# A change to a kernel

A Trainium2 kernel in raw Bass. Each change is traced through the code before it is run; then its result is given, and at the end why.

## The inputs

From the reference program:

~~~python
D_MODEL = 1024
BATCH = 1
SEQ = 1024
DEPTH = 1
DEC_BATCH = 8
DEC_SEQ = 1
PAST_LEN = 8192
PAGE_SIZE = 128
E_CONV = D_MODEL
E_POOL = D_MODEL
CONV_WIDTH = 31
CONV_BUF = CONV_WIDTH - 1
POOL_WINDOWS = (2, 4, 8, 16)
N_POOL_GROUPS = len(POOL_WINDOWS)
POOL_GROUP = E_POOL // N_POOL_GROUPS
POOL_BUF = max(POOL_WINDOWS) - 1
N_BRANCH = 2
D_IN = 3 * E_CONV + 2 * E_POOL + N_BRANCH * D_MODEL
RMS_EPS = 1e-6
LN_EPS = 1e-5
kernel_name = "conv_pool_gated_hybrid_step"
_drawn_inputs = setup_inputs
def setup_inputs(seed: int = 0) -> dict:
    key = jax.random.key(seed)
    ks = jax.random.split(key, 24)
    f32 = jnp.float32
    nrm = lambda k, s, sc: jax.random.normal(k, s, f32) * sc
    return {
        "x_prompt": nrm(ks[0], (BATCH, SEQ, D_MODEL), 1.0),
        "x_sample": nrm(ks[1], (DEC_BATCH, DEC_SEQ, D_MODEL), 1.0),
        "state_conv": nrm(ks[2], (DEPTH, DEC_BATCH, CONV_BUF, E_CONV), 1.0),
        "state_pool": nrm(ks[3], (DEPTH, DEC_BATCH, POOL_BUF, E_POOL), 1.0),
        "c_prompt": nrm(ks[4], (BATCH, D_MODEL), 1.0),
        "c_sample": nrm(ks[5], (DEC_BATCH, D_MODEL), 1.0),
        "w_ada": nrm(ks[6], (DEPTH, D_MODEL, 3 * D_MODEL), 0.5 * D_MODEL ** -0.5),
        "b_ada": nrm(ks[7], (DEPTH, 3 * D_MODEL), 0.01),
        "g_norm": 1.0 + nrm(ks[8], (DEPTH, D_MODEL), 0.02),
        "w_in": nrm(ks[9], (DEPTH, D_MODEL, D_IN), D_MODEL ** -0.5),
        "w_dw": nrm(ks[10], (DEPTH, CONV_WIDTH, E_CONV), CONV_WIDTH ** -0.5),
        "b_dw": nrm(ks[11], (DEPTH, E_CONV), 0.01),
        "ln_g": 1.0 + nrm(ks[12], (DEPTH, E_CONV), 0.02),
        "ln_b": nrm(ks[13], (DEPTH, E_CONV), 0.01),
        "w_a_out": nrm(ks[14], (DEPTH, E_CONV, D_MODEL), E_CONV ** -0.5),
        "w_grp": nrm(ks[15], (DEPTH, N_POOL_GROUPS, POOL_GROUP, POOL_GROUP), POOL_GROUP ** -0.5),
        "pool_scale": 1.0 + nrm(ks[16], (DEPTH, E_POOL), 0.1),
        "w_b_out": nrm(ks[17], (DEPTH, E_POOL, D_MODEL), E_POOL ** -0.5),
        "w_out": nrm(ks[18], (DEPTH, D_MODEL, D_MODEL), D_MODEL ** -0.5),
        "g_final": 1.0 + nrm(ks[19], (D_MODEL,), 0.02),
    }
def setup_inputs(seed=0):
    import zlib
    import numpy as np
    out = dict(_drawn_inputs(seed))
    spreads = {}
    factors = {'b_ada': 4.135,
     'g_norm': 2.839,
     'b_dw': 8.0,
     'ln_g': 8.0,
     'ln_b': 8.0,
     'pool_scale': 5.896,
     'g_final': 2.836}
    for name, (base, spread) in spreads.items():
        noise = np.random.default_rng([zlib.crc32(name.encode()), seed]).standard_normal(out[name].shape)
        drawn = base * np.exp(spread * noise) if base else spread * noise
        out[name] = __import__('jax').numpy.asarray(drawn.astype(out[name].dtype))
    for name, factor in factors.items():
        out[name] = (out[name] * factor).astype(out[name].dtype)
    return out
~~~

## The kernel

This version passes the check below. Parts that the changes do not touch are left out, as marked.

~~~python
from contextlib import ExitStack
import concourse.bass as bass
from concourse import mybir
F32 = mybir.dt.float32
F32R = mybir.dt.float32r
ACT = mybir.ActivationFunctionType
ALU = mybir.AluOpType
AX_X = mybir.AxisListType.X
P = 128
D = 1024
SEQ = 1024
NSAMP = 8
TOK = SEQ + NSAMP
CHUNKS = 3
CW = TOK // CHUNKS
KT = D // P
PAIRS = KT // 2
CONV_W = 31
CONV_BUF = CONV_W - 1
POOL_MAX = 16
POOL_BUF = POOL_MAX - 1
DOUBLINGS = 4
NMOD = 1 + NSAMP
ADA_CHUNK = 512
ADA_BLOCKS = ADA_CHUNK // P
QUAD = 32
QUADS = P // QUAD
TOKBS = 4
TOKB = CW // TOKBS
RMS_EPS = 1e-6
LN_EPS = 1e-5
PAIR_JOBS = [
# ... lines 33 to 37 left out
JOBS_PER_PAIR = len(PAIR_JOBS)
MAIN_PER_PAIR = sum(kind != "pool_mix" for kind, _, _ in PAIR_JOBS)
MIX_WIDTH = 2 * P
PAIR_TOTAL = PAIRS * JOBS_PER_PAIR
JOB_B = PAIR_TOTAL
JOB_A = JOB_B + KT
JOB_OUT = JOB_A + KT
JOBS = JOB_OUT + KT
W_IN_PART = {"glu_value": 0, "glu_gate": 1, "conv_z": 2, "pool_in": 3, "pool_z": 4, "merge_a": 5, "merge_b": 6}
TAPS_AT = {1: (1, 4), 2: (2, 5), 3: (0, 5), 4: (2, 5), 5: (2, 5), 6: (2, 5), 7: (2, 5), 8: (0, 1), 9: (0, 1), 10: (0, 4),
           12: (0, 6), 14: (0, 5)}
LAST_TAPS_AT = {1: (1, 5), 2: (2, 5), 3: (0, 5), 4: (2, 5), 5: (2, 5), 6: (2, 5), 7: (2, 6), 8: (0, 1), 9: (0, 1), 10: (0, 3),
                11: (0, 2), 12: (0, 6), 13: (0, 2)}
assert sum(map(sum, TAPS_AT.values())) == sum(map(sum, LAST_TAPS_AT.values())) == 2 * CONV_W
SHORT_NEXT = [i for i in range(JOBS_PER_PAIR - 1) if PAIR_JOBS[i + 1][0] == "pool_mix"]
WARM_SUMS = 10
WARM_ADA = ((0, 4), (0, 8), (0, 0), (0, 0))
WARM_TURN = (3, 9, 0, 0)
WARM_FIRST = 4
WARM_FINAL = 6
SUMS_0_AT = 5
SUMS_1_AT = 6
SPREAD_AT = 3
OUT_PARTS = [(0, 0, 4), (0, 4, KT), (1, 0, 4), (1, 4, KT), (2, 0, 2), (2, 2, 4), (2, 4, 6), (2, 6, KT)]
N_PAR = CONV_W + 2
N_POOLC = DOUBLINGS + 1 + 2 * POOL_MAX
def main_index(i):
    return sum(kind != "pool_mix" for kind, _, _ in PAIR_JOBS[:i])
def evacs(engine, i):
    return sum(e == engine for _, _, e in PAIR_JOBS[:i + 1])
ACT_EVACS = evacs("act", JOBS_PER_PAIR - 1)
DVE_EVACS = evacs("dve", JOBS_PER_PAIR - 1)
def build(nc, t):
    with ExitStack() as ctx:
        base = (nc.sbuf_base + 31) // 32 * 32
        def at(name, shape, dt, offset):
            return nc.alloc_sbuf_tensor_at(name, [P] + shape, dt, offset=offset)
        ROW = TOK * 4
# ... lines 76 to 87 left out
        def g_place(name, shape, dt):
            size = 4
            for n in shape:
                size *= n
            o = cursor[0]
            cursor[0] += (size + 31) // 32 * 32
            return at(name, shape, dt, o)
# ... lines 95 to 103 left out
        w_raw = g_place("w_raw", [2, KT * P], F32)
        w_hi = g_place("w_hi", [2, KT * P], F32R)
        w_lo = g_place("w_lo", [2, KT * P], F32R)
# ... lines 107 to 134 left out
        G_NORM, LN_G, LN_B, G_FINAL = range(4)
        ps = ctx.enter_context(nc.psum_tensor("ps", [P, 2, CHUNKS, 512], F32))
        aux = ctx.enter_context(nc.psum_tensor("aux", [P, 2, 512], F32))
        def ps_job(s):
            return ps[:, s % 2, :, 0:CW]
        ada_bank = [ps[:, 1, 0, :], ps[:, 1, 2, :], aux[:, 1, :], aux[:, 0, :]]
        def by_chunk(ap):
            return ap.rearrange("p (c t) -> p c t", c=CHUNKS)
        def cols(c):
            return slice(c * CW, (c + 1) * CW)
        def sem(name):
            return ctx.enter_context(nc.semaphore(name))
# ... lines 147 to 183 left out
        gate_ready = sem("gate_ready")
        w_hi_done = sem("w_hi_done")
        w_lo_done = sem("w_lo_done")
        pe_done = sem("pe_done")
        act_evac = sem("act_evac")
        dve_evac = sem("dve_evac")
        u_ready = sem("u_ready")
# ... lines 191 to 220 left out
        y_out_ready = sem("y_out_ready")
        dve_chain = sem("dve_chain")
        LINKS = 1 + 2 * (1 + (2 + CONV_W) + (DOUBLINGS + 2 + 1))
        block = ctx.enter_context(nc.Block())
        @block.sync
        def _(sp):
            for n in range(4):
                sp.dma_start(bf[:, 2 * n:2 * n + 2, :], t["x_t"][:, 2 * n:2 * n + 2, :]).then_inc(x_loaded[n], 16)
            for s in range(2):
                sp.dma_start(w_raw[:, s, :], t["w_main"][s]).then_inc(raw_full[s], 16)
            for q in range(4):
                if q == 1:
# ... lines 233 to 238 left out
                    sp.dma_start(ada_raw[:, q, k, :], t["w_ada"][q][:, k, :]).then_inc(ada_loaded[q][half], 16)
            sp.dma_start(par_all[:], t["par"]).then_inc(par_loaded, 16)
            sp.dma_start(poolc_all[:], t["poolc"]).then_inc(par_loaded, 16)
            with sp.Fori(0, PAIRS) as g:
                sp.wait_ge(conv_state_stored, g * 32 + 32)
                sp.wait_ge(pool_state_stored, g * 32 + 32)
                for i in range(JOBS_PER_PAIR):
                    sp.wait_ge(w_lo_done, g * JOBS_PER_PAIR + (i + 1))
                    n = (i + 2) % JOBS_PER_PAIR
                    if PAIR_JOBS[n][0] == "pool_mix":
                        sp.dma_start(w_raw[:, i % 2, 0:MIX_WIDTH],
# ... lines 250 to 269 left out
                sp.wait_ge(conv_done, g * 2 + 2)
                sp.dma_start(t["y_conv"][:, bass.ds(g * 2 + 1, 1)], conv_y[:, 1:2, :]).then_inc(y_free[1], 16)
            def load_main(s):
                sp.wait_ge(w_lo_done, s - 1)
                sp.dma_start(w_raw[:, s % 2, :], t["w_main"][s - PAIR_TOTAL + PAIRS * MAIN_PER_PAIR]).then_inc(raw_full[s % 2], 16)
            load_main(JOB_B + 2)
            for n in range(4):
# ... lines 277 to 281 left out
            load_main(JOB_B + 3)
            sp.wait_ge(pe_done, PAIR_TOTAL)
            for k in range(4):
                sp.wait_ge(stage_free[k], 16 * (PAIRS if k < 2 else 2 * PAIRS + 1))
            for n in range(4):
                rows = slice(2 * n, 2 * n + 2)
# ... lines 288 to 303 left out
            for s in range(JOB_A + 5, JOB_OUT + 3):
                load_main(s)
            sp.wait_ge(pe_done, JOB_OUT)
            sp.dma_start(hf[:, 0:2, :], t["x_t"][:, 0:2]).then_inc(xres_loaded[0], 16)
            load_main(JOB_OUT + 3)
# ... lines 309 to 317 left out
        @block.gpsimd
        def _(pool):
            nc.gpsimd.memset(c_act[:], 0.0).then_inc(c_padded, 1)
            nc.gpsimd.memset(ones[:], 1.0 / D)
            nc.gpsimd.memset(eps[:, 0:1], RMS_EPS)
            nc.gpsimd.memset(row_mean[:], 0.0)
            nc.gpsimd.memset(eps[:, 1:2], LN_EPS).then_inc(ones_ready, 1)
            pool.wait_ge(ada_done, 4)
            nc.gpsimd.memset(conv_u[:, :, 0:CONV_BUF], 0.0)
            nc.gpsimd.memset(pool_u[:, :, 0:POOL_MAX], 0.0)
            nc.gpsimd.memset(pool_s[:, :, 0:POOL_MAX], 0.0).then_inc(pads_ready, 1)
        @block.tensor
        def _(pe):
            def modulation_product(bank, k, w):
                quad = slice(k % QUADS * QUAD, (k % QUADS + 1) * QUAD)
                return nc.tensor.matmul(bank[quad, :], c_act[:, k, :], w[:, k, :], start=(k < QUADS), stop=(k >= KT - QUADS),
                                        tile_position=(0, k % QUADS * QUAD))
            def modulation_turn(bank, rows):
                for j in range(ADA_BLOCKS):
                    last = nc.tensor.matmul(bank[:, j * NMOD:(j + 1) * NMOD], rows[:, j * P:(j + 1) * P], pick[:], start=True, stop=True)
                return last
            def keep_warm(n):
                for _ in range(n):
                    nc.tensor.matmul(ps[:, 0, 0, 0:P], ones[:], ones[:], start=True, stop=True)
            def ada(q, half):
                if (q, half) == (0, 0):
                    pe.wait_ge(c_ready, 1)
                if q >= 2 and half == 0:
                    pe.wait_ge(x_std_ready, 4 - q)
                keep_warm(WARM_ADA[q][half])
                pe.wait_ge(ada_loaded[q][half], 16)
                for k in range(half * KT // 2, (half + 1) * KT // 2):
                    last = modulation_product(ada_bank[q], k, ada_raw[:, q, :, :])
                if half == 1:
                    last.then_inc(ada_done, 1)
            def turn(q):
                keep_warm(WARM_TURN[q])
                pe.wait_ge(ada_rows_ready, q + 1)
                modulation_turn(ada_bank[q], ada_rows[:, q % 2, :]).then_inc(ada_turned, 1)
            def token_sums(out, row, done):
                nc.tensor.matmul(out, ones[:], row, start=True, stop=True).then_inc(done, 1)
            pe.wait_ge(ones_ready, 1)
            pe.wait_ge(x_squared, KT - 2)
# ... lines 361 to 365 left out
            def k_step(s_par, k, w_cols, rhs_hi, rhs_lo, n_k, chunks=range(CHUNKS)):
                wh = w_hi[:, s_par, w_cols]
                wl = w_lo[:, s_par, w_cols]
                for c in chunks:
                    out = ps[:, s_par, c, 0:CW]
                    nc.tensor.matmul(out, wh, rhs_hi[:, cols(c)], start=(k == 0), stop=False)
                    nc.tensor.matmul(out, wh, rhs_lo[:, cols(c)], start=False, stop=False)
                for c in chunks:
                    last = nc.tensor.matmul(ps[:, s_par, c, 0:CW], wl, rhs_hi[:, cols(c)], start=False, stop=(k == n_k - 1))
                return last
            def h_step(i, k):
                return k_step(i % 2, k, slice(k * P, (k + 1) * P), hr[:, k, :], hr[:, KT + k, :], KT)
            def pair_job(g, i):
                kind, tile, _ = PAIR_JOBS[i]
                pe.wait_ge(w_lo_done, g * JOBS_PER_PAIR + (i + 1))
                if i < 2:
                    pe.wait_ge(act_evac, g * ACT_EVACS + (i + 1))
                elif PAIR_JOBS[i - 2][2] == "act":
                    pe.wait_ge(act_evac, g * ACT_EVACS + (2 + evacs("act", i - 2)))
                else:
                    pe.wait_ge(dve_evac, g * DVE_EVACS + evacs("dve", i - 2))
                if kind == "pool_mix":
                    if tile == 0:
                        pe.wait_ge(p_lo_done, g * 2 + 2)
                    for k in range(2):
                        last = k_step(i % 2, k, slice(k * P, (k + 1) * P), pool_p[:, k, :], pool_p[:, 2 + k, :], 2)
                else:
                    for k in range(KT):
                        last = h_step(i, k)
                last.then_inc(pe_done, 1)
            together = KT - 3
            def side_by_side(k):
                if k == 0:
                    pe.wait_ge(w_lo_done, 2)
                    pe.wait_ge(ada_mod_done, 2)
                    pe.wait_ge(x_std_ready, CHUNKS)
                pe.wait_ge(h_lo_done, k + 1)
                h_step(0, k)
                h_step(1, k)
# ... lines 405 to 433 left out
            def job(s_par, hi, lo, after_k=None, before_k=None):
                for k in range(KT):
                    if before_k:
                        before_k(k)
                    last = k_step(s_par, k, slice(k * P, (k + 1) * P), hi[k], lo[k], KT)
                    if after_k:
                        after_k(k)
                last.then_inc(pe_done, 1)
            b_hi = [gr[:, k, :] for k in range(KT)]
            b_lo = [gr[:, KT + k, :] for k in range(KT)]
            def mean_third(k):
                if k == 3:
                    pe.wait_ge(mean_ready, 1)
                    token_sums(aux[:, 0, 0:CW], row_mean[:, cols(2)], mean_done)
            def var_sums(k):
                if k == 2:
                    pe.wait_ge(y_sq_summed, KT - 1)
                    pe.wait_ge(mean_ready, CHUNKS)
                    for c in range(2):
                        token_sums(aux[:, c, 0:CW], sq_sum[:, cols(c)], y_var_done)
                if k == 4:
                    pe.wait_ge(y_std_ready, 1)
                    token_sums(aux[:, 0, 0:CW], sq_sum[:, cols(2)], y_var_done)
            def job_pairs(first, count, hi, lo):
                for s in range(first, first + count):
                    pe.wait_ge(w_lo_done, s + 1)
                    pe.wait_ge(dve_evac, PAIRS * DVE_EVACS + s - 1 - JOB_B)
                    job(s % 2, hi, lo)
            pe.wait_ge(y_summed, 2 * PAIRS)
            for c in range(2):
                token_sums(aux[:, c, 0:CW], row_mean[:, cols(c)], mean_done)
            for s in range(JOB_B, JOB_B + 4):
                pe.wait_ge(w_lo_done, s + 1)
                if s == JOB_B:
                    pe.wait_ge(dve_evac, PAIRS * DVE_EVACS)
                elif s == JOB_B + 1:
                    pe.wait_ge(act_evac, 2 + PAIRS * ACT_EVACS)
                else:
                    pe.wait_ge(dve_evac, PAIRS * DVE_EVACS + s - 1 - JOB_B)
                job(s % 2, b_hi, b_lo,
                    after_k={JOB_B: mean_third, JOB_B + 3: var_sums}.get(s),
                    before_k=(lambda k: pe.wait_ge(b_lo_done, k + 1)) if s == JOB_B else None)
            job_pairs(JOB_B + 4, 4, b_hi, b_lo)
            a_hi = [br[:, k, :] for k in range(KT)]
            a_lo = [hr[:, k, :] for k in range(KT)]
            def single(s, hi, lo, before_k=None):
                pe.wait_ge(w_lo_done, s + 1)
                pe.wait_ge(dve_evac, PAIRS * DVE_EVACS + s - 1 - JOB_B)
                job(s % 2, hi, lo, before_k=before_k)
            def gate_chunk(n):
                pe.wait_ge(gate_loaded, 16 * (n + 1))
                for k in range(KT):
                    last = modulation_product(aux[:, n, :], k, gate_raw)
                last.then_inc(gate_done, 1)
            def gate_turn(n):
                pe.wait_ge(gate_rows_ready, n + 1)
                modulation_turn(aux[:, n, :], gate_rows).then_inc(gate_turned, 1)
# ... lines 491 to 500 left out
            m_hi, m_lo = b_hi, b_lo
            single(JOB_OUT, m_hi, m_lo, before_k=lambda k: pe.wait_ge(m_lo_done, k + 1))
            job_pairs(JOB_OUT + 1, 4, m_hi, m_lo)
            single(JOB_OUT + 5, m_hi, m_lo)
            def token_columns(c, rows):
                for b in range(TOKBS):
                    for n, row in enumerate(rows):
                        t0 = c * CW + b * TOKB
                        last = nc.tensor.matmul(aux[0:TOKB, c % 2, b:b + 1], row[:, t0:t0 + TOKB], ones[:, 0:1],
                                                start=(n == 0), stop=(n == len(rows) - 1))
                last.then_inc(f_var_done, 1)
            def spread(c):
                pe.wait_ge(f_inverse_ready, c)
                for b in range(TOKBS):
                    column = tok_rstd[0:TOKB, c * TOKBS + b:c * TOKBS + b + 1]
                    last = nc.tensor.matmul(aux[:, c % 2, b * TOKB:(b + 1) * TOKB], column.broadcast_to([TOKB, P]),
                                            eye[0:TOKB, :], start=True, stop=True)
                last.then_inc(f_spread, 1)
            def last_product(c, s, after_k={}):
                if c == 0:
                    pe.wait_ge(w_lo_done, s + 1)
                    pe.wait_ge(dve_evac, PAIRS * DVE_EVACS + s - 1 - JOB_B)
                for k in range(KT):
                    last = k_step(s % 2, k, slice(k * P, (k + 1) * P), m_hi[k], m_lo[k], KT, chunks=[c])
                    if k in after_k:
                        after_k[k]()
                last.then_inc(pe_done, 1)
            def sums_0():
                pe.wait_ge(x_new_summed, 1)
                token_sums(aux[:, 0, 0:CW], sq_sum[:, cols(0)], f_var_done)
            def sums_1():
                pe.wait_ge(x_new_summed, 2)
                token_columns(1, [sq_sum])
# ... lines 534 to 543 left out
            pe.wait_ge(x_new_squared, KT - 2 + 2 * CHUNKS)
            token_columns(2, [sq_sum, bf[:, KT - 1, :]])
            spread(2)
        def weight_columns(i):
            return MIX_WIDTH if PAIR_JOBS[i % JOBS_PER_PAIR][0] == "pool_mix" else KT * P
        @block.scalar
        def _(act):
            def split_hi(slot, n, loaded):
                act.wait_ge(raw_full[slot], loaded)
                nc.scalar.activation(w_hi[:, slot, 0:n], w_raw[:, slot, 0:n], ACT.Copy).then_inc(w_hi_done, 1)
            act.dma_start(c_in[:], t["c_t"]).then_inc(c_loaded, 16)
            act.sem_inc(act_evac, 2)
            act.sem_inc(stage_free[2], 16)
            act.sem_inc(stage_free[3], 16)
# ... lines 558 to 564 left out
            def ada_out(q):
                act.wait_ge(ada_done, q + 1)
                if q >= 2:
                    act.wait_ge(ada_turned, q - 1)
                nc.scalar.activation(ada_rows[:, q % 2, :], ada_bank[q], ACT.Copy).then_inc(ada_rows_ready, 1)
            def h_hi(e):
                act.wait_ge(h_scaled, e + 1)
                nc.scalar.activation(bf[:, e, 0:SEQ], bf[:, e, 0:SEQ], ACT.Identity, bias=mod[:, e // 2, e % 2, 0:1]).then_inc(h_shifted, 1)
                act.wait_ge(h_shifted, e + 1)
                nc.scalar.activation(hr[:, e, :], bf[:, e, :], ACT.Copy).then_inc(h_hi_done, 1)
            for e in range(KT):
                act.wait_ge(x_loaded[e // 2], 16)
                nc.scalar.activation(hf[:, e, :], bf[:, e, :], ACT.Square).then_inc(x_squared, 1)
            for s in range(2):
                split_hi(s, KT * P, 16)
            for c in range(CHUNKS):
                src = ps[:, 1, 1, 0:CW] if c == 2 else aux[:, c, 0:CW]
                act.wait_ge(x_var_done, c + 1)
# ... lines 583 to 588 left out
            STAGED = {4: (0, "sig_a"), 5: (1, "sig_a"), 6: (2, "sig_b"), 7: (3, "sig_b"), 13: (2, "silu_z"), 15: (3, "silu_z")}
            def pair_step(g, i):
                kind, tile, engine = PAIR_JOBS[i]
                act.wait_ge(pe_done, g * JOBS_PER_PAIR + (i + 1))
                raw_count = g * (JOBS_PER_PAIR // 2 * 16) + 16 * ((i + 2) // 2 + 1)
                if i in SHORT_NEXT:
                    split_hi(i % 2, weight_columns(i + 2), raw_count)
                if engine == "act":
                    src = ps_job(i)
                    if kind == "glu_gate":
                        if tile == 1:
                            act.wait_ge(dve_evac, g * DVE_EVACS + 1)
                        dst, func = sig[:], ACT.Sigmoid
                    elif kind in ("merge_a", "merge_b"):
                        slot = STAGED[i][0]
                        if slot >= 2:
                            act.wait_ge(stage_free[slot], g * 32 + 16)
                        dst, func = stage[slot], ACT.Sigmoid
                    elif kind == "pool_in":
                        if tile == 0:
                            act.wait_ge(pool_state_stored, g * 32 + 32)
                        dst, func = pool_u[:, tile, POOL_MAX:POOL_MAX + TOK], ACT.Copy
                    elif kind == "pool_z":
                        act.wait_ge(stage_free[tile], g * 16 + 16)
                        dst, func = stage[tile], ACT.Silu
                    else:
                        act.wait_ge(stage_free[2 + tile], g * 32 + 32)
                        dst, func = stage[2 + tile], ACT.Silu
                    nc.scalar.activation(by_chunk(dst), src, func).then_inc(act_evac, 1)
                if i not in SHORT_NEXT:
                    split_hi(i % 2, weight_columns(i + 2), raw_count)
                if i in STAGED:
                    slot, name = STAGED[i]
                    act.wait_ge(act_evac, g * ACT_EVACS + (2 + evacs("act", i)))
                    act.dma_start(t[name][:, bass.ds(g * 2 + tile, 1)] if not isinstance(g, int) else t[name][:, 2 * g + tile:2 * g + tile + 1],
                                  stage[slot].rearrange("p (a t) -> p a t", a=1)).then_inc(stage_free[slot], 16)
                if i in (8, 9):
                    act.wait_ge(p_ready, g * 2 + (i - 7))
                    nc.scalar.activation(pool_p[:, tile, :], sig[:], ACT.Copy).then_inc(p_hi_done, 1)
            with act.Fori(0, PAIRS - 1) as g:
                for i in range(JOBS_PER_PAIR):
# ... lines 630 to 632 left out
            for e in range(KT):
                if e == 0:
                    act.wait_ge(dve_evac, PAIRS * DVE_EVACS)
                    act.wait_ge(y_free[0], 16 * (PAIRS + 1))
                    act.wait_ge(y_free[1], 16 * (PAIRS + 1))
# ... lines 638 to 640 left out
                    act.wait_ge(y_summed, 2 * PAIRS)
                nc.scalar.activation(gr[:, e, :], bf[:, e, :], ACT.Copy).then_inc(b_hi_done, 1)
            pair_step(PAIRS - 1, JOBS_PER_PAIR - 1)
            def split_for(s):
                if s + 2 < JOBS:
                    act.wait_ge(pe_done, s + 1)
                    split_hi(s % 2, KT * P, 16 * ((s + 2) // 2 + 1))
            for c in range(CHUNKS):
                act.wait_ge(mean_done, c + 1)
                nc.scalar.activation(row_mean[:, cols(c)], aux[:, c % 2, 0:CW], ACT.Copy).then_inc(mean_ready, 1)
            for e in range(KT):
                if e == 4:
# ... lines 653 to 660 left out
            def silu_y(e):
                act.wait_ge(y_normed, e + 1)
                nc.scalar.activation(bf[:, e, :], bf[:, e, :], ACT.Silu, bias=vecs[:, LN_B, e:e + 1],
                                     scale=vecs[:, LN_G, e:e + 1]).then_inc(y_silu, 1)
            silu_y(0)
            silu_y(1)
# ... lines 667 to 683 left out
            def final_square(n, m, t0, t1):
                row = hf[:, KT + m, t0:t1]
                act.wait_ge(x_new_ready, n + 1)
                nc.scalar.activation(bf[:, m, t0:t1], row, ACT.Square).then_inc(x_new_squared, 1)
                act.wait_ge(x_new_squared, n + 1)
                nc.scalar.activation(row, row, ACT.Copy, scale=vecs[:, G_FINAL, m:m + 1]).then_inc(x_new_scaled, 1)
# ... lines 690 to 702 left out
        def _(dve):
# ... lines 704 to 706 left out
            def link(ins):
                links[0] += 1
                ins.then_inc(dve_chain, 1)
                g = at_pair[0]
                dve.wait_ge(dve_chain, links[0] if g is None else g * LINKS + links[0])
            def split_lo(slot, n, count):
                dve.wait_ge(w_hi_done, count)
                v.tensor_tensor(w_lo[:, slot, 0:n], w_raw[:, slot, 0:n], w_hi[:, slot, 0:n].bitcast(F32), ALU.subtract).then_inc(w_lo_done, 1)
            def wide(ap, n):
                return ap.unsqueeze(2).broadcast_to([P, ap.shape[1], n])
# ... lines 717 to 720 left out
            def modulation(q):
                dve.wait_ge(ada_turned, q + 1)
                link(v.tensor_tensor(mod[:, q, :, :], ada_bank[q][:, 0:ADA_BLOCKS * NMOD].rearrange("p (j n) -> p j n", j=ADA_BLOCKS),
                                     wide(ada_b[:, q, :], NMOD), ALU.add))
                link(v.scalar_tensor_tensor(out=mod[:, q, 2:4, :], in0=mod[:, q, 2:4, :], scalar=1.0,
                                                in1=wide(vecs[:, G_NORM, 2 * q:2 * q + 2], NMOD), op0=ALU.add, op1=ALU.mult))
                dve.sem_inc(ada_mod_done, 1)
# ... lines 728 to 732 left out
            def h_samples(q):
                xs = bf[:, 2 * q:2 * q + 2, SEQ:TOK]
                link(v.tensor_tensor(xs, xs, mod[:, q, 2:4, 1:NMOD], ALU.mult))
                link(v.tensor_tensor(xs, xs, row_rstd[:, SEQ:TOK].unsqueeze(1).broadcast_to([P, 2, NSAMP]), ALU.mult))
                v.tensor_tensor(xs, xs, mod[:, q, 0:2, 1:NMOD], ALU.add)
            def h_tile(e):
                q, j = e // 2, e % 2
                xp = bf[:, e, 0:SEQ]
                v.scalar_tensor_tensor(out=xp, in0=xp, scalar=mod[:, q, 2 + j, 0:1], in1=row_rstd[:, 0:SEQ], op0=ALU.mult, op1=ALU.mult).then_inc(h_scaled, 1)
            def h_lo(e):
                dve.wait_ge(h_hi_done, e + 1)
                v.tensor_tensor(hr[:, KT + e, :], bf[:, e, :], hr[:, e, :].bitcast(F32), ALU.subtract).then_inc(h_lo_done, 1)
# ... lines 745 to 758 left out
            LEVELS = [pool_u, pool_s]
            def tap(x, k):
                y = conv_y[:, x, 0:SEQ]
                if k == 0:
                    return v.tensor_scalar(y, conv_u[:, x, 0:SEQ], par[:, x, 0:1], par[:, x, CONV_W:CONV_W + 1], ALU.mult, ALU.add)
                return v.scalar_tensor_tensor(out=y, in0=conv_u[:, x, k:k + SEQ], scalar=par[:, x, k:k + 1], in1=y, op0=ALU.mult, op1=ALU.add)
            def conv_samples(g, x):
                if x == 0:
                    dve.wait_ge(ext_loaded, g * 32 + 32)
                ys = conv_y[:, x, SEQ:TOK]
                link(v.tensor_tensor(prod[:], ext_conv[:, x, :, :], wide(par[:, x, 0:CONV_W], NSAMP), ALU.mult))
                link(v.tensor_reduce(ys, prod[:].rearrange("p k s -> p s k"), AX_X, ALU.add))
                v.tensor_scalar(ys, ys, par[:, x, CONV_W:CONV_W + 1], None, ALU.add)
            def taps(g, n):
                for _ in range(n):
                    x, k = divmod(tap_at[0], CONV_W)
                    if k == 0:
                        dve.wait_ge(y_free[x], g * 16 + 16)
                        conv_samples(g, x)
                    link(tap(x, k))
                    if k == CONV_W - 1:
                        v.tensor_tensor(row_mean[:], row_mean[:], conv_y[:, x, :], ALU.add).then_inc(y_summed, 1)
                        dve.sem_inc(conv_done, 1)
                    tap_at[0] += 1
            def pool_tile(g, x, split):
                u = pool_u[:, x, :]
                levels = [u, pool_s[:, 0, :], pool_s[:, 1, :], pool_s[:, 0, :], pool_s[:, 1, :]]
                for n in range(DOUBLINGS):
                    src, dst = levels[n], levels[n + 1]
                    back = 1 << n
                    link(v.scalar_tensor_tensor(out=dst[:, POOL_MAX:POOL_MAX + SEQ], in0=src[:, POOL_MAX - back:POOL_MAX + SEQ - back],
                                                scalar=poolc[:, n:n + 1], in1=src[:, POOL_MAX:POOL_MAX + SEQ], op0=ALU.mult, op1=ALU.add))
                    if n == 0:
                        split()
                full = sig[:]
                sums = levels[DOUBLINGS]
                v.scalar_tensor_tensor(out=full[:, POOL_MAX:SEQ], in0=sums[:, 2 * POOL_MAX:POOL_MAX + SEQ], scalar=poolc[:, DOUBLINGS:DOUBLINGS + 1],
                                       in1=u[:, 2 * POOL_MAX:POOL_MAX + SEQ], op0=ALU.mult, op1=ALU.subtract)
                inv = poolc[:, DOUBLINGS + 1:DOUBLINGS + 1 + POOL_MAX]
                v.tensor_tensor(full[:, 0:POOL_MAX], sums[:, POOL_MAX:2 * POOL_MAX], inv, ALU.mult)
                win = poolc[:, DOUBLINGS + 1 + POOL_MAX:N_POOLC]
                link(v.tensor_tensor(prod[:, 0:POOL_MAX, :], ext_pool[:, x, :, :], wide(win, NSAMP), ALU.mult))
                link(v.tensor_reduce(full[:, SEQ:TOK], prod[:, 0:POOL_MAX, :].rearrange("p k s -> p s k"), AX_X, ALU.add))
                v.tensor_tensor(full[:, 0:POOL_MAX], full[:, 0:POOL_MAX], u[:, POOL_MAX:2 * POOL_MAX], ALU.subtract)
                v.tensor_tensor(full[:, SEQ:TOK], full[:, SEQ:TOK], u[:, POOL_MAX + SEQ:POOL_MAX + TOK], ALU.subtract).then_inc(p_ready, 1)
            def pool_lo(g, x):
                dve.wait_ge(p_hi_done, g * 2 + (x + 1))
                link(v.tensor_tensor(pool_p[:, 2 + x, :], sig[:], pool_p[:, x, :].bitcast(F32), ALU.subtract))
                dve.sem_inc(p_lo_done, 1)
            tap_at = [0]
            def pair_step(g, i):
                kind, tile, engine = PAIR_JOBS[i]
                dve.wait_ge(pe_done, g * JOBS_PER_PAIR + (i + 1))
                if i == 0:
                    tap_at[0] = 0
                    if isinstance(g, int):
                        v.tensor_copy(par[:], par_all[:, g, :, :])
                        link(v.tensor_copy(poolc[:], poolc_all[:, g, :]))
                    else:
                        v.tensor_copy(par[:], par_all[:, bass.ds(g, 1), :, :].rearrange("p a x n -> p (a x) n"))
                        link(v.tensor_copy(poolc[:], poolc_all[:, bass.ds(g, 1), :].rearrange("p a n -> p (a n)")))
                if kind == "glu_value":
                    dve.wait_ge(act_evac, g * ACT_EVACS + (2 + evacs("act", i - 1)))
                    if tile == 0:
                        dve.wait_ge(conv_state_stored, g * 32 + 32)
                        dve.wait_ge(ext_loaded, g * 32 + 32)
                    link(v.tensor_tensor(by_chunk(conv_u[:, tile, CONV_BUF:CONV_BUF + TOK]), ps_job(i), by_chunk(sig[:]), ALU.mult))
                    dve.sem_inc(dve_evac, 1)
                    v.tensor_copy(ext_conv[:, tile, CONV_BUF, :], conv_u[:, tile, CONV_BUF + SEQ:CONV_BUF + TOK]).then_inc(u_ready, 1)
                    dve.wait_ge(u_ready, g * 4 + (tile + 1))
                if kind == "pool_mix":
                    dve.wait_ge(act_evac, g * ACT_EVACS + (2 + evacs("act", 10 + tile)))
                    e = g * 2 + tile
                    dst = bf[:, e, :] if isinstance(g, int) else bf[:, bass.ds(e, 1), :].rearrange("p a t -> p (a t)")
                    v.scalar_tensor_tensor(out=by_chunk(dst), in0=ps_job(i), scalar=par[:, tile, CONV_W + 1:CONV_W + 2],
                                           in1=by_chunk(stage[tile]), op0=ALU.mult, op1=ALU.mult).then_inc(dve_evac, 1)
                def split():
                    split_lo(i % 2, weight_columns(i + 2), g * JOBS_PER_PAIR + (i + 3))
                before, after = (LAST_TAPS_AT if isinstance(g, int) else TAPS_AT).get(i, (0, 0))
                taps(g, before)
                if i in (8, 9):
                    dve.wait_ge(act_evac, g * ACT_EVACS + (2 + evacs("act", i)))
                    if tile == 1:
                        pool_lo(g, 0)
                    v.tensor_copy(ext_pool[:, tile, POOL_BUF, :], pool_u[:, tile, POOL_MAX + SEQ:POOL_MAX + TOK]).then_inc(u_ready, 1)
                    pool_tile(g, tile, split)
                if i == 10:
                    pool_lo(g, 1)
                if i not in (8, 9):
                    split()
                taps(g, after)
            with dve.Fori(0, PAIRS - 1) as g:
                at_pair[0] = g
# ... lines 852 to 859 left out
                dve.wait_ge(b_hi_done, e + 1)
                v.tensor_tensor(gr[:, KT + e, :], bf[:, e, :], gr[:, e, :].bitcast(F32), ALU.subtract).then_inc(b_lo_done, 1)
            pair_step(PAIRS - 1, JOBS_PER_PAIR - 1)
            def split_for(s):
                if s + 2 < JOBS:
                    split_lo(s % 2, KT * P, s + 3)
            def merge_b(m):
                s = JOB_B + m
                dve.wait_ge(pe_done, s + 1)
                dve.wait_ge(sigb_loaded[m // 2], 16)
                row = hf[:, KT + m, :]
                v.tensor_tensor(by_chunk(row), ps_job(s), by_chunk(row), ALU.mult).then_inc(dve_evac, 1)
            dve.wait_ge(mean_ready, CHUNKS)
            for e in range(KT):
                dve.wait_ge(y_loaded[e // 2], 16)
                v.tensor_tensor(bf[:, e, :], bf[:, e, :], row_mean[:], ALU.subtract).then_inc(y_centred, 1)
                if e == 5:
                    merge_b(0)
                    split_for(JOB_B)
            for e in range(1, KT):
                dve.wait_ge(y_squared, e + 1)
                v.tensor_tensor(sq_sum, hf[:, 0, :] if e == 1 else sq_sum, hf[:, e, :], ALU.add).then_inc(y_sq_summed, 1)
                dve.wait_ge(y_sq_summed, e)
                if e == 4:
                    merge_b(1)
                    split_for(JOB_B + 1)
            merge_b(2)
            split_for(JOB_B + 2)
            for c in range(CHUNKS):
                dve.wait_ge(y_std_ready, c + 1)
                link(v.reciprocal(row_rstd[:, cols(c)], row_rstd[:, cols(c)]))
            for e in range(KT):
                if e == 3:
                    merge_b(3)
                    split_for(JOB_B + 3)
                last = v.tensor_tensor(bf[:, e, :], bf[:, e, :], row_rstd, ALU.mult)
                last.then_inc(y_normed, 1)
            dve.wait_ge(siluz_loaded, 16)
            dve.wait_ge(y_normed, KT)
            for e in range(KT):
                dve.wait_ge(y_silu, e + 1)
                v.tensor_tensor(full_a, bf[:, e, :], hf[:, e, :], ALU.mult).then_inc(a_full, 1)
                if e in (1, 3, 5):
                    merge_b(4 + e // 2)
                    split_for(JOB_B + 4 + e // 2)
                dve.wait_ge(a_hi_done, e + 1)
                link(v.tensor_tensor(hr[:, e, :], full_a, br[:, e, :].bitcast(F32), ALU.subtract))
                dve.sem_inc(a_lo_done, 1)
            merge_b(7)
            split_for(JOB_B + 7)
            for m in range(KT):
                s = JOB_A + m
                dve.wait_ge(pe_done, s + 1)
                dve.wait_ge(siga_loaded[min(m // 2, 1)], 16)
                t_row, m_row = gf[:, KT + m, :], hf[:, KT + m, :]
                v.tensor_tensor(by_chunk(t_row), ps_job(s), by_chunk(t_row), ALU.mult).then_inc(dve_evac, 1)
                dve.wait_ge(dve_evac, PAIRS * DVE_EVACS + s + 1 - JOB_B)
                v.tensor_tensor(m_row, t_row, m_row, ALU.add).then_inc(m_full, 1)
                split_for(s)
                dve.wait_ge(m_hi_done, m + 1)
                v.tensor_tensor(gr[:, KT + m, :], m_row, gr[:, m, :].bitcast(F32), ALU.subtract).then_inc(m_lo_done, 1)
                if m in (4, 5):
                    n = m - 4
                    dve.wait_ge(gate_turned, n + 1)
                    v.tensor_tensor(mod[:, 4 + n, :, :], aux[:, n, 0:ADA_BLOCKS * NMOD].rearrange("p (j n) -> p j n", j=ADA_BLOCKS),
                                    wide(ada_b[:, 4 + n, :], NMOD), ALU.add).then_inc(gate_ready, 1)
            def new_x(m, c0, c1):
                gate = mod[:, 4 + m // 4, m % 4, :]
                for c in range(c0, c1):
                    w = min(CW, SEQ - c * CW)
                    last = v.scalar_tensor_tensor(out=hf[:, KT + m, c * CW:c * CW + w], in0=ps[:, (JOB_OUT + m) % 2, c, 0:w],
                                                  scalar=gate[:, 0:1], in1=hf[:, m, c * CW:c * CW + w], op0=ALU.mult, op1=ALU.add)
                if c1 == CHUNKS:
                    xs = hf[:, KT + m, SEQ:TOK]
                    link(v.tensor_tensor(xs, ps[:, (JOB_OUT + m) % 2, CHUNKS - 1, CW - NSAMP:CW], gate[:, 1:NMOD], ALU.mult))
                    last = v.tensor_tensor(xs, xs, hf[:, m, SEQ:TOK], ALU.add)
                return last
            dve.wait_ge(gate_ready, 2)
            for m in range(KT - 2):
                dve.wait_ge(pe_done, JOB_OUT + m + 1)
                dve.wait_ge(xres_loaded[min(m // 2, 1)], 16)
                link(new_x(m, 0, CHUNKS))
                dve.sem_inc(dve_evac, 1)
                dve.sem_inc(x_new_ready, 1)
                split_for(JOB_OUT + m)
                if m >= 1:
                    dve.wait_ge(x_new_squared, m + 1)
                    link(v.tensor_tensor(sq_sum, bf[:, 0, :] if m == 1 else sq_sum, bf[:, m, :], ALU.add))
            def last_x(c, m):
                n = 2 * c + m - (KT - 2)
                dve.wait_ge(pe_done, JOBS - 2 + n + 1)
                new_x(m, c, c + 1).then_inc(x_new_ready, 1)
            def last_sum(c, tiles):
                for m in tiles:
                    dve.wait_ge(x_new_squared, 2 * c + m + 1)
                    ins = v.tensor_tensor(sq_sum[:, cols(c)], sq_sum[:, cols(c)], bf[:, m, cols(c)], ALU.add)
                    if m != tiles[-1]:
                        link(ins)
                ins.then_inc(x_new_summed, 1)
            def inverse(c):
                dve.wait_ge(f_std_ready, c + 1)
                column = tok_rstd[0:TOKB, c * TOKBS:(c + 1) * TOKBS]
                v.reciprocal(column, column).then_inc(f_inverse_ready, 1)
            parts = iter(OUT_PARTS)
            def norm(rstd):
                c, m0, m1 = next(parts)
                dve.wait_ge(x_new_scaled, KT + 2 * c)
                rows = hf[:, KT + m0:KT + m1, cols(c)]
                v.tensor_tensor(rows, rows, rstd.unsqueeze(1).broadcast_to([P, m1 - m0, CW]), ALU.mult).then_inc(y_out_ready, 1)
# ... lines 969 to 990 left out
def kernel(**inputs):
# ... lines 992 to 996 left out
    def channel_major(x):
        return x.T.reshape(KT, P, -1).transpose(1, 0, 2)
    def column_blocks(w, width=P):
        k, n = w.shape
        return w.reshape(k // P, P, n // width, width).transpose(2, 1, 0, 3).reshape(n // width, P, -1)
    w_in = {kind: column_blocks(a["w_in"][0][:, part * D:(part + 1) * D]) for kind, part in W_IN_PART.items()}
    main = [w_in[kind][2 * g + tile] for g in range(PAIRS) for kind, tile, _ in PAIR_JOBS if kind != "pool_mix"]
# ... lines 1004 to 1010 left out
    def column(x):
        return x.reshape(KT, P).T
# ... lines 1013 to 1021 left out
    def state(x):
        return x.transpose(2, 1, 0).reshape(KT, P, x.shape[1], NSAMP).transpose(1, 0, 2, 3)
    sent = {
# ... lines 1025 to 1027 left out
        "pick": np.tile(np.eye(QUAD, NMOD, dtype=np.float32), (QUADS, 1)),
# ... lines 1029 to 1035 left out
    t = {k: nc.dram_tensor(k, v.shape, F32, kind="ExternalInput").ap() for k, v in sent.items()}
    outs = {"y": [P, KT, TOK], "conv_p": [P, KT, CONV_BUF], "conv_s": [P, KT, CONV_BUF, NSAMP],
            "pool_p": [P, KT, POOL_BUF], "pool_s": [P, KT, POOL_BUF, NSAMP]}
    for k, shape in outs.items():
        t[k] = nc.dram_tensor(k, shape, F32, kind="ExternalOutput").ap()
    for k in ("y_conv", "sig_a", "sig_b", "silu_z"):
        t[k] = nc.dram_tensor(k, [P, KT, TOK], F32, kind="Internal").ap()
    build(nc, t)
    r = run_bass_kernel_spmd(nc, [sent], core_ids=[0]).results[0]
    def rows(x):
        return x.transpose(2, 1, 0).reshape(x.shape[2], D)
# ... lines 1047 to 1051 left out
~~~

## The check

Each version is built for the chip and then run in the instruction-level simulator with its race detector on. The run must end, and the outputs must be finite and agree with the reference within bounds. A version can fail by a data race, a semaphore race, a deadlock, NaN or inf, wrong values, a read of memory that it has not written, or a refusal by the build. The simulator fills memory that was never written with NaN and refuses most reads of bytes that still belong to an earlier tile.

## Change 1, to the kernel above

~~~diff
--- before.py
+++ after.py
@@ -184,6 +184,8 @@
         gate_ready = sem("gate_ready")
         w_hi_done = sem("w_hi_done")
         w_lo_done = sem("w_lo_done")
+        w_neg_done = sem("w_neg_done")
+        lo_landed = [sem("lo_landed0"), sem("lo_landed1")]
         pe_done = sem("pe_done")
         act_evac = sem("act_evac")
         dve_evac = sem("dve_evac")
@@ -221,6 +223,13 @@
         y_out_ready = sem("y_out_ready")
         dve_chain = sem("dve_chain")
         LINKS = 1 + 2 * (1 + (2 + CONV_W) + (DOUBLINGS + 2 + 1))
+        def wait_lo(engine, s):
+            if s < 2:
+                engine.wait_ge(w_lo_done, s + 1)
+            else:
+                engine.wait_ge(lo_landed[s % 2], 16 * (s // 2))
+        def weight_columns(i):
+            return MIX_WIDTH if PAIR_JOBS[i % JOBS_PER_PAIR][0] == "pool_mix" else KT * P
         block = ctx.enter_context(nc.Block())
         @block.sync
         def _(sp):
@@ -239,11 +248,11 @@
                     sp.dma_start(ada_raw[:, q, k, :], t["w_ada"][q][:, k, :]).then_inc(ada_loaded[q][half], 16)
             sp.dma_start(par_all[:], t["par"]).then_inc(par_loaded, 16)
             sp.dma_start(poolc_all[:], t["poolc"]).then_inc(par_loaded, 16)
-            with sp.Fori(0, PAIRS) as g:
+            for g in range(PAIRS):
                 sp.wait_ge(conv_state_stored, g * 32 + 32)
                 sp.wait_ge(pool_state_stored, g * 32 + 32)
                 for i in range(JOBS_PER_PAIR):
-                    sp.wait_ge(w_lo_done, g * JOBS_PER_PAIR + (i + 1))
+                    wait_lo(sp, g * JOBS_PER_PAIR + i)
                     n = (i + 2) % JOBS_PER_PAIR
                     if PAIR_JOBS[n][0] == "pool_mix":
                         sp.dma_start(w_raw[:, i % 2, 0:MIX_WIDTH],
@@ -270,7 +279,7 @@
                 sp.wait_ge(conv_done, g * 2 + 2)
                 sp.dma_start(t["y_conv"][:, bass.ds(g * 2 + 1, 1)], conv_y[:, 1:2, :]).then_inc(y_free[1], 16)
             def load_main(s):
-                sp.wait_ge(w_lo_done, s - 1)
+                wait_lo(sp, s - 2)
                 sp.dma_start(w_raw[:, s % 2, :], t["w_main"][s - PAIR_TOTAL + PAIRS * MAIN_PER_PAIR]).then_inc(raw_full[s % 2], 16)
             load_main(JOB_B + 2)
             for n in range(4):
@@ -326,6 +335,10 @@
             nc.gpsimd.memset(conv_u[:, :, 0:CONV_BUF], 0.0)
             nc.gpsimd.memset(pool_u[:, :, 0:POOL_MAX], 0.0)
             nc.gpsimd.memset(pool_s[:, :, 0:POOL_MAX], 0.0).then_inc(pads_ready, 1)
+            for s in range(2, JOBS):
+                n = weight_columns(s) if s < PAIR_TOTAL else KT * P
+                pool.wait_ge(w_neg_done, s - 1)
+                pool.dma_start(w_lo[:, s % 2, 0:n], w_raw[:, s % 2, 0:n], accum_op=ALU.add).then_inc(lo_landed[s % 2], 16)
         @block.tensor
         def _(pe):
             def modulation_product(bank, k, w):
@@ -377,9 +390,11 @@
                 return k_step(i % 2, k, slice(k * P, (k + 1) * P), hr[:, k, :], hr[:, KT + k, :], KT)
             def pair_job(g, i):
                 kind, tile, _ = PAIR_JOBS[i]
-                pe.wait_ge(w_lo_done, g * JOBS_PER_PAIR + (i + 1))
+                wait_lo(pe, g * JOBS_PER_PAIR + i)
                 if i < 2:
                     pe.wait_ge(act_evac, g * ACT_EVACS + (i + 1))
+                    if i == 0 and g > 0:
+                        pe.wait_ge(dve_evac, g * DVE_EVACS)
                 elif PAIR_JOBS[i - 2][2] == "act":
                     pe.wait_ge(act_evac, g * ACT_EVACS + (2 + evacs("act", i - 2)))
                 else:
@@ -456,14 +471,14 @@
                     token_sums(aux[:, 0, 0:CW], sq_sum[:, cols(2)], y_var_done)
             def job_pairs(first, count, hi, lo):
                 for s in range(first, first + count):
-                    pe.wait_ge(w_lo_done, s + 1)
+                    wait_lo(pe, s)
                     pe.wait_ge(dve_evac, PAIRS * DVE_EVACS + s - 1 - JOB_B)
                     job(s % 2, hi, lo)
             pe.wait_ge(y_summed, 2 * PAIRS)
             for c in range(2):
                 token_sums(aux[:, c, 0:CW], row_mean[:, cols(c)], mean_done)
             for s in range(JOB_B, JOB_B + 4):
-                pe.wait_ge(w_lo_done, s + 1)
+                wait_lo(pe, s)
                 if s == JOB_B:
                     pe.wait_ge(dve_evac, PAIRS * DVE_EVACS)
                 elif s == JOB_B + 1:
@@ -477,7 +492,7 @@
             a_hi = [br[:, k, :] for k in range(KT)]
             a_lo = [hr[:, k, :] for k in range(KT)]
             def single(s, hi, lo, before_k=None):
-                pe.wait_ge(w_lo_done, s + 1)
+                wait_lo(pe, s)
                 pe.wait_ge(dve_evac, PAIRS * DVE_EVACS + s - 1 - JOB_B)
                 job(s % 2, hi, lo, before_k=before_k)
             def gate_chunk(n):
@@ -518,7 +533,7 @@
                 last.then_inc(f_spread, 1)
             def last_product(c, s, after_k={}):
                 if c == 0:
-                    pe.wait_ge(w_lo_done, s + 1)
+                    wait_lo(pe, s)
                     pe.wait_ge(dve_evac, PAIRS * DVE_EVACS + s - 1 - JOB_B)
                 for k in range(KT):
                     last = k_step(s % 2, k, slice(k * P, (k + 1) * P), m_hi[k], m_lo[k], KT, chunks=[c])
@@ -544,13 +559,13 @@
             pe.wait_ge(x_new_squared, KT - 2 + 2 * CHUNKS)
             token_columns(2, [sq_sum, bf[:, KT - 1, :]])
             spread(2)
-        def weight_columns(i):
-            return MIX_WIDTH if PAIR_JOBS[i % JOBS_PER_PAIR][0] == "pool_mix" else KT * P
         @block.scalar
         def _(act):
-            def split_hi(slot, n, loaded):
+            def split_hi(slot, n, loaded, first=False):
                 act.wait_ge(raw_full[slot], loaded)
                 nc.scalar.activation(w_hi[:, slot, 0:n], w_raw[:, slot, 0:n], ACT.Copy).then_inc(w_hi_done, 1)
+                if not first:
+                    nc.scalar.activation(w_lo[:, slot, 0:n], w_raw[:, slot, 0:n], ACT.Copy, scale=-1.0).then_inc(w_neg_done, 1)
             act.dma_start(c_in[:], t["c_t"]).then_inc(c_loaded, 16)
             act.sem_inc(act_evac, 2)
             act.sem_inc(stage_free[2], 16)
@@ -576,7 +591,7 @@
                 act.wait_ge(x_loaded[e // 2], 16)
                 nc.scalar.activation(hf[:, e, :], bf[:, e, :], ACT.Square).then_inc(x_squared, 1)
             for s in range(2):
-                split_hi(s, KT * P, 16)
+                split_hi(s, KT * P, 16, first=True)
             for c in range(CHUNKS):
                 src = ps[:, 1, 1, 0:CW] if c == 2 else aux[:, c, 0:CW]
                 act.wait_ge(x_var_done, c + 1)
@@ -780,7 +795,7 @@
                         v.tensor_tensor(row_mean[:], row_mean[:], conv_y[:, x, :], ALU.add).then_inc(y_summed, 1)
                         dve.sem_inc(conv_done, 1)
                     tap_at[0] += 1
-            def pool_tile(g, x, split):
+            def pool_tile(g, x):
                 u = pool_u[:, x, :]
                 levels = [u, pool_s[:, 0, :], pool_s[:, 1, :], pool_s[:, 0, :], pool_s[:, 1, :]]
                 for n in range(DOUBLINGS):
@@ -788,8 +803,6 @@
                     back = 1 << n
                     link(v.scalar_tensor_tensor(out=dst[:, POOL_MAX:POOL_MAX + SEQ], in0=src[:, POOL_MAX - back:POOL_MAX + SEQ - back],
                                                 scalar=poolc[:, n:n + 1], in1=src[:, POOL_MAX:POOL_MAX + SEQ], op0=ALU.mult, op1=ALU.add))
-                    if n == 0:
-                        split()
                 full = sig[:]
                 sums = levels[DOUBLINGS]
                 v.scalar_tensor_tensor(out=full[:, POOL_MAX:SEQ], in0=sums[:, 2 * POOL_MAX:POOL_MAX + SEQ], scalar=poolc[:, DOUBLINGS:DOUBLINGS + 1],
@@ -832,8 +845,6 @@
                     dst = bf[:, e, :] if isinstance(g, int) else bf[:, bass.ds(e, 1), :].rearrange("p a t -> p (a t)")
                     v.scalar_tensor_tensor(out=by_chunk(dst), in0=ps_job(i), scalar=par[:, tile, CONV_W + 1:CONV_W + 2],
                                            in1=by_chunk(stage[tile]), op0=ALU.mult, op1=ALU.mult).then_inc(dve_evac, 1)
-                def split():
-                    split_lo(i % 2, weight_columns(i + 2), g * JOBS_PER_PAIR + (i + 3))
                 before, after = (LAST_TAPS_AT if isinstance(g, int) else TAPS_AT).get(i, (0, 0))
                 taps(g, before)
                 if i in (8, 9):
@@ -841,11 +852,9 @@
                     if tile == 1:
                         pool_lo(g, 0)
                     v.tensor_copy(ext_pool[:, tile, POOL_BUF, :], pool_u[:, tile, POOL_MAX + SEQ:POOL_MAX + TOK]).then_inc(u_ready, 1)
-                    pool_tile(g, tile, split)
+                    pool_tile(g, tile)
                 if i == 10:
                     pool_lo(g, 1)
-                if i not in (8, 9):
-                    split()
                 taps(g, after)
             with dve.Fori(0, PAIRS - 1) as g:
                 at_pair[0] = g
@@ -860,9 +869,6 @@
                 dve.wait_ge(b_hi_done, e + 1)
                 v.tensor_tensor(gr[:, KT + e, :], bf[:, e, :], gr[:, e, :].bitcast(F32), ALU.subtract).then_inc(b_lo_done, 1)
             pair_step(PAIRS - 1, JOBS_PER_PAIR - 1)
-            def split_for(s):
-                if s + 2 < JOBS:
-                    split_lo(s % 2, KT * P, s + 3)
             def merge_b(m):
                 s = JOB_B + m
                 dve.wait_ge(pe_done, s + 1)
@@ -875,23 +881,19 @@
                 v.tensor_tensor(bf[:, e, :], bf[:, e, :], row_mean[:], ALU.subtract).then_inc(y_centred, 1)
                 if e == 5:
                     merge_b(0)
-                    split_for(JOB_B)
             for e in range(1, KT):
                 dve.wait_ge(y_squared, e + 1)
                 v.tensor_tensor(sq_sum, hf[:, 0, :] if e == 1 else sq_sum, hf[:, e, :], ALU.add).then_inc(y_sq_summed, 1)
                 dve.wait_ge(y_sq_summed, e)
                 if e == 4:
                     merge_b(1)
-                    split_for(JOB_B + 1)
             merge_b(2)
-            split_for(JOB_B + 2)
             for c in range(CHUNKS):
                 dve.wait_ge(y_std_ready, c + 1)
                 link(v.reciprocal(row_rstd[:, cols(c)], row_rstd[:, cols(c)]))
             for e in range(KT):
                 if e == 3:
                     merge_b(3)
-                    split_for(JOB_B + 3)
                 last = v.tensor_tensor(bf[:, e, :], bf[:, e, :], row_rstd, ALU.mult)
                 last.then_inc(y_normed, 1)
             dve.wait_ge(siluz_loaded, 16)
@@ -901,12 +903,10 @@
                 v.tensor_tensor(full_a, bf[:, e, :], hf[:, e, :], ALU.mult).then_inc(a_full, 1)
                 if e in (1, 3, 5):
                     merge_b(4 + e // 2)
-                    split_for(JOB_B + 4 + e // 2)
                 dve.wait_ge(a_hi_done, e + 1)
                 link(v.tensor_tensor(hr[:, e, :], full_a, br[:, e, :].bitcast(F32), ALU.subtract))
                 dve.sem_inc(a_lo_done, 1)
             merge_b(7)
-            split_for(JOB_B + 7)
             for m in range(KT):
                 s = JOB_A + m
                 dve.wait_ge(pe_done, s + 1)
@@ -915,7 +915,6 @@
                 v.tensor_tensor(by_chunk(t_row), ps_job(s), by_chunk(t_row), ALU.mult).then_inc(dve_evac, 1)
                 dve.wait_ge(dve_evac, PAIRS * DVE_EVACS + s + 1 - JOB_B)
                 v.tensor_tensor(m_row, t_row, m_row, ALU.add).then_inc(m_full, 1)
-                split_for(s)
                 dve.wait_ge(m_hi_done, m + 1)
                 v.tensor_tensor(gr[:, KT + m, :], m_row, gr[:, m, :].bitcast(F32), ALU.subtract).then_inc(m_lo_done, 1)
                 if m in (4, 5):
@@ -941,7 +940,6 @@
                 link(new_x(m, 0, CHUNKS))
                 dve.sem_inc(dve_evac, 1)
                 dve.sem_inc(x_new_ready, 1)
-                split_for(JOB_OUT + m)
                 if m >= 1:
                     dve.wait_ge(x_new_squared, m + 1)
                     link(v.tensor_tensor(sq_sum, bf[:, 0, :] if m == 1 else sq_sum, bf[:, m, :], ALU.add))
~~~

### Trace

1. Diff inventory, in order.
- New semaphores `w_neg_done` and `lo_landed[2]`; new helper `wait_lo`; `weight_columns` moved above the block.
- SP: `Fori` becomes a Python loop, and its waits and `load_main` use `wait_lo`.
- Pool: 86 accumulating DMAs from `w_raw` into `w_lo`.
- PE: `w_lo_done` waits become `wait_lo`; one added `dve_evac` wait at `i == 0 and g > 0`.
- ACT: `split_hi` also writes `w_lo = -w_raw`, except for the first two.
- DVE: every later `split_lo` is removed.

2. Arithmetic. Could `-w_raw + w_raw` give zero? `w_lo` is F32R, like `w_hi`, and both come from `ACT.Copy`. Negation keeps the magnitude, so the negated copy holds `-w_hi`, and the DMA adds `w_raw` to it. The result is `w_raw - w_hi`, the old `ALU.subtract` result. It is not zero.

3. Legality of the DMA. Source is F32, destination F32R, with accumulate. The Trainium skill's DMA page gives both cast and accumulate to GpSimd-issued DMAs and counts a float32r destination as a cast. Both ends are SBUF. Rows are 256 or 1024 elements, partition is dim 0, and no element is named twice. The skill does not say that the combination is barred.

4. Counts. Sixteen jobs per pair give PAIR_TOTAL = 64, JOB_B = 64, JOBS = 88. Pool runs s = 2..87 and waits for `w_neg_done` s-1, so 1..86. ACT's step for job s-2 emits the negation for s, in order; `split_for` stops at s + 2 < 88, giving 86. For s = 2, `lo_landed[0]` reaches 16 = 16*(2//2); s = 3 puts 16 in `lo_landed[1]`; s = 64 needs 512 in slot 0; s = 87 needs 688 in slot 1. All match.

5. Can two DMAs on one `lo_landed` overlap, so that a partial count meets a wait? DMA s+2 needs the negation for s+2, which needs `pe_done` s+1. PE passed `wait_lo(pe, s)` before that, so DMA s had its full 16. One DMA per semaphore is in flight.

6. Slot reuse. The negation overwrites `w_lo[s%2]` after `pe_done` of job s-2, the last reader. The accumulate starts after `w_neg_done`, so it sees the negated data landed. SP refills `w_raw` only after the landing, which also follows ACT's two reads. PE's `w_hi` read is covered too: ACT is strict FIFO by the skill, and the `w_neg_done` instruction follows the `w_hi` one. Jobs 0 and 1 keep `w_lo_done` values 1 and 2; the initial split is in left-out DVE lines that the diff leaves alone.

7. Widths. Pool uses `weight_columns(s)`, ACT `weight_columns(i + 2)` for the same job: 256 for pool_mix, 1024 otherwise. After PAIR_TOTAL both use KT*P. No stale columns are added.

8. What did the old `w_lo_done` wait imply about DVE? For job 0 of pair g it implied DVE had passed job 14 of the previous pair. The printed cases place DVE evacuations at glu_value (1, 3) and pool_mix (12, 14), so DVE_EVACS = 4 and ACT_EVACS = 12. PE waits for `act_evac` g*12+1, which reaches only job 13. Job 14 shares PSUM half 0 with job 0. The added `pe.wait_ge(dve_evac, g * DVE_EVACS)` is 4 at g = 1 and 12 at g = 3: it closes this. Job 1 waits for g*12+2, which is job 15.

9. Stage slots 0 and 1. ACT writes merge_a at jobs 4 and 5 with no `stage_free` wait, while DVE reads the old contents at jobs 12 and 14. ACT's `pe_done` follows PE job 0, which now waits for those evacuations. Closed by the same line.

10. `sig`, `pool_p`, `pool_u`. Job 12 waits for `p_lo_done` g*2+2, so DVE has finished with `sig` before the next pair's gate. ACT passed `p_ready` for both tiles before rewriting `pool_u`; `pool_p` is rewritten after PE's job 14 through `pe_done`.

11. Tail PSUM. JOB_B waits for `dve_evac` 16, JOB_B+1 for `act_evac` 50, and later jobs for s-1-JOB_B beyond 16. Mean, variance, gate and final `aux` uses keep their own semaphores where printed.

12. DVE neighbours. Removing `split()` from `pool_tile` leaves each level in `link`, which waits for its own increment. In the JOB_A loop `m_hi_done` still follows `m_full`; in the output loop `link(new_x(...))` stays. The `y_sq_summed` wait stays in the square sums.

13. Deadlock. Pool first waits for `ada_done` 4, which the startup reaches without job 2. Then raw load, ACT negation, Pool DMA, PE job, and `pe_done` form a forward chain. SP at i = 15 waits for a landing whose negation needs `pe_done` of job 13 only. Its `conv_done` wait needs DVE taps, which no longer stand behind splits that wait for `w_hi_done`.

14. `wait_lo` tests `s < 2` and `pair_job` tests `g > 0`: both need a Python integer. SP was unrolled for that. PE's pair loop lies in left-out lines, unchanged, so whether its `g` is an integer cannot be read. SP's left-out lines 250 to 269, 277 to 281 and 288 to 303 may also have leaned on DVE progress implied by the old wait; printed companions such as `conv_done` g*2+2 order the DVE reads before the next pair.

15. Weighing. No printed line gives a certain fault. The riskiest new access is PE's overwrite of PSUM half 0 at a pair's start, closed by the added `dve_evac` wait; the accumulate itself is closed by `w_neg_done` and `lo_landed`. Residual risk sits in PE's unseen loop and the builder's treatment of an accumulating F32R DMA. The forecast is a pass.

Verdict before the run: it passes the check (chance of passing: 69 in 100).

### Result

The version passed the check. It also gave the right result on a Trainium2 chip.

## Why change 1 passed

A near version failed with a data race:

~~~text
PsumBankConflict: PSUM bank conflict (core 0): PE WRITE(ps) and the earlier DVE READ(ps) both use PSUM bank 0, partitions 0-31, and nothing orders them: the earlier instruction is DVE instruction #144 and engine PE is only synchronized with DVE instructions through #137.
[cut]
~~~

From that version to this one:

~~~diff
--- before.py
+++ after.py
@@ -394,4 +394,6 @@
                 if i < 2:
                     pe.wait_ge(act_evac, g * ACT_EVACS + (i + 1))
+                    if i == 0 and g > 0:
+                        pe.wait_ge(dve_evac, g * DVE_EVACS)
                 elif PAIR_JOBS[i - 2][2] == "act":
                     pe.wait_ge(act_evac, g * ACT_EVACS + (2 + evacs("act", i - 2)))
~~~

The change takes the weight split off DVE, and an ordering that nobody had written down goes with it. In the first kernel, PE's wait on `w_lo_done` before job 0 of a pair also meant that DVE had passed job 14 of the previous pair: `split_lo` for the new job came after the `pool_mix` evacuation. Now `wait_lo` waits for Pool's DMA in `lo_landed`, which follows ACT's negation and carries no such fact.

The remaining wait is too weak. `act_evac` starts at 2, so `g * ACT_EVACS + 1` proves 11 of the previous pair's 12 ACT evacuations, none of them job 14. Jobs 14 and 0 share `ps[:, 0]`, since `ps_job` uses `s % 2`.

The line that keeps it right is `pe.wait_ge(dve_evac, g * DVE_EVACS)`: 4 at g = 1, 12 at g = 3. The near version lacks only that guarded wait. Its message has a PE write and the earlier read by DVE instruction #144 on `ps` bank 0 with nothing ordering them, and PE synchronized only through #137. The message names no job, but the added wait runs only before job 0, and the only evacuation it adds to what PE had already waited for is job 14's. The message and the Trainium skill's PSUM page agree that two engines on one bank and quadrant need an order. Job 1 is covered by `act_evac` g*12+2, which reaches job 15.

The trace in hindsight. The forecast was right. Step 8 decided it: it recovered the DVE ordering carried by the old `w_lo_done` wait, counted `act_evac` only as far as job 13, and closed job 14 with the added `dve_evac` wait. Recounted, 64, 88, 86, 512, 688, 4, 12, 16 and 50 all hold. Steps 8 to 10 took job positions from printed uses, since most of `PAIR_JOBS` is left out. Steps 12 and 14 rested partly on left-out ACT, SP and PE lines. The result settles that PE's pair loop builds with `g > 0`, that the accumulating DMA into F32R is accepted and gives right values, also on the chip, and that the unseen SP lines hold in this version.

To carry over. When work that signals a semaphore moves from one engine to another, list what each old wait on it also proved about the first engine, above all its PSUM evacuations, and find an explicit wait for each. Check also which engine each count belongs to: here the bank was left open because job 14 is evacuated by DVE, and no count of `act_evac` in this code proves a DVE evacuation of job 14 before job 0.
